# A change to a kernel

A Trainium2 kernel in raw Bass. Each change is traced through the code before it is run; then its result is given, and at the end why.

## The inputs

From the reference program:

~~~python
D_MODEL = 1024
BATCH = 1
SEQ = 256
DEPTH = 2
GRID_W = 64
CTX_LEN = 256
EPS = 1e-6
FOURIER_HEADS = 4
FOURIER_HEAD_DIM = D_MODEL // 8
FOURIER_WIDTH = FOURIER_HEADS * FOURIER_HEAD_DIM
HEAD_DIM = 64
N_Q_HEADS = (D_MODEL // 2) // HEAD_DIM
N_KV_HEADS = 2
GQA_GROUP = N_Q_HEADS // N_KV_HEADS
ATTN_WIDTH = N_Q_HEADS * HEAD_DIM
KV_WIDTH = N_KV_HEADS * HEAD_DIM
Q_END = FOURIER_WIDTH + ATTN_WIDTH
IN_WIDTH = Q_END + 2 * KV_WIDTH
MIX_WIDTH = FOURIER_WIDTH + ATTN_WIDTH
WINDOW = 128
BLOCK = 128
ROPE_THETA = 10000.0
POOL_WINDOWS = (2, 4, 8, 16)
POOL_GROUP = D_MODEL // len(POOL_WINDOWS)
FFN_HIDDEN = ((-(-8 * D_MODEL // 3)) + 255) // 256 * 256
N_EVEN = (DEPTH + 1) // 2
N_ODD = DEPTH // 2
DEPTH_2 = 1
DN_HEADS = 8
DN_HEAD_DIM = 128
DN_W = DN_HEADS * DN_HEAD_DIM
DN_CONV = 4
DN_CHUNK = 64
NSA_HEADS = 16
NSA_GROUPS = 4
NSA_REP = NSA_HEADS // NSA_GROUPS
NSA_HEAD_DIM = 64
NSA_W = NSA_HEADS * NSA_HEAD_DIM
NSA_KV_W = NSA_GROUPS * NSA_HEAD_DIM
NEG = -1e30
def setup_inputs(seed=0):
    out = dict(first_inputs(seed))
    for name, value in second_inputs(seed + 1).items():
        if name != "x":
            out[name + "_2"] = value
    return out
def setup_inputs(seed=0):
    import zlib
    import numpy as np
    out = dict(_drawn_inputs(seed))
    spreads = {}
    factors = {'ctx': 2.927,
     'norm_mix_g': 3.026,
     'attn_sink': 64.0,
     'norm_mix_2': 4.391,
     'dn_out_norm_2': 8.0,
     'nsa_q_norm_2': 8.0,
     'nsa_k_norm_cmp_2': 200.0,
     'nsa_k_norm_slc_2': 92.262,
     'nsa_k_norm_win_2': 34.4,
     'cmp_pos_k_2': 8.0,
     'cmp_pos_v_2': 29.736,
     'norm_mlp_2': 12.586}
    for name, (base, spread) in spreads.items():
        noise = np.random.default_rng([zlib.crc32(name.encode()), seed]).standard_normal(out[name].shape)
        drawn = base * np.exp(spread * noise) if base else spread * noise
        out[name] = __import__('jax').numpy.asarray(drawn.astype(out[name].dtype))
    for name, factor in factors.items():
        out[name] = (out[name] * factor).astype(out[name].dtype)
    return out
~~~

## The kernel

This version passes the check below. Parts that the changes do not touch are left out, as marked.

~~~python
from contextlib import ExitStack
import numpy as np
import concourse.bass as bass
from concourse import mybir
F32 = mybir.dt.float32
F32R = mybir.dt.float32r
ALU = mybir.AluOpType
ACT = mybir.ActivationFunctionType
AX = mybir.AxisListType.X
D = 1024
T = 256
KT = 8
EPS = 1e-6
# ... lines 14 to 25 left out
def weight_plan():
    p = []
    def add(name, n, size=SLOT, split=True, first=0):
        p.extend((name, first + i, size, split) for i in range(n))
# ... lines 30 to 40 left out
    for layer in range(2):
# ... lines 42 to 49 left out
        for j in range(11):
            add(f"w2_{layer}", 1, first=j)
            if ADA_DOWN[layer](j):
                of, i = next(rows)
                add(f"adaT{of}", 1, split=False, first=i)
        if layer == 0:
# ... lines 56 to 66 stand in the diff
    add("gn", 8)
    add("gd", 8)
# ... lines 69 to 101 left out
    def up(self, *steps):
        self.n += 1
        for s in steps:
            assert self.value.setdefault(s, self.n) == self.n, s
        return self.sem, 1
    def note(self, step):
        assert self.value.setdefault(step, self.n) == self.n, step
    def now(self):
        return self.sem, self.n
    def at(self, *step):
        step = step[0] if len(step) == 1 else step
        return self.sem, self.value[step] if self.counted else 0
# ... lines 114 to 116 left out
    def wait_ge(self, sem, value):
        if self.seen.get(id(sem), 0) < value:
            self.seen[id(sem)] = value
            self.eng.wait_ge(sem, value)
# ... lines 121 to 129 left out
    def take(self, *until):
        i = self.n % self.count
        self.n += 1
        before, self.until[i] = self.until[i], until
        return i, before
# ... lines 135 to 175 left out
    def take(self, name, ahead=AHEAD):
        n = self.unit
        c, o, size = UNITS[n]
        assert PLAN[c][0] == name, (name, PLAN[c])
        if o == 0:
            assert c == self.chunk, (name, c, self.chunk)
            self.chunk += 1
        self.unit += 1
        new = self.split_to(n)
        for k in range(n + 1, min(n + ahead + 1, len(UNITS))):
            if k >= self.split:
                if self.uheld[k % NUNIT] or not self.may_load(UNITS[k][0]):
                    break
                new += self.split_to(k)
        self.fetch()
        return n, new
    def done(self, n):
        self.uheld[n % NUNIT] = False
# ... lines 194 to 196 left out
PLAN, EXTRA = weight_plan()
NS = NSLOT + NEXTRA
def slots_of_plan():
    slot_of, earlier = [], []
# ... lines 201 to 226 left out
def program(nc, a):
    ctx = ExitStack()
    with ctx:
        area = [ctx]
        def sb(name, shape, dt=F32):
            return area[-1].enter_context(nc.sbuf_tensor("sb_" + name, shape, dt))
# ... lines 233 to 238 left out
        bank = [ctx.enter_context(nc.psum_tensor(f"bank{i}", [128, 512], F32)) for i in range(8)]
        RG, RO, RA = (0, 1, 2), (3, 7), (4, 5, 6)
        RGS, RAS = (0, 1), (2, 4, 5, 6)
        pe, act, dve, pool = Mark(sem("s_pe")), Mark(sem("s_act")), Mark(sem("s_dve")), Mark(sem("s_pool"))
        hi_done, lo_dve = Mark(sem("s_hi")), Mark(sem("s_lo_dve"))
        s_slot = [sem(f"s_slot{i}") for i in range(NS)]
        s_col, s_con0, s_x, s_c, s_ctx, s_con1, s_con2 = [sem(f"s_in{i}") for i in range(7)]
# ... lines 246 to 252 left out
        xh = sb("xh", [128, KT, T], F32R)
        xl = sb("xl", [128, KT, T], F32R)
        sq = sb("sq", [128, KT, T])
        tmp = sb("tmp", [128, 6, T])
        rs = sb("rs", [128, T])
        mods = sb("mods", [128, 2, 48])
        cmod = sb("cmod", [128, 16])
        scl = sb("scl", [128, 8, 8])
        gcol = sb("gcol", [128, 8])
        warm = sb("warm", [128, 1])
# ... lines 263 to 293 left out
        z8 = sb("z8", [128, 8, T])
        close()
        close()
        scope()
# ... lines 298 to 303 stand in the diff
        beta = sb("beta", [128, 2, 8])
        gg = sb("gg", [128, 2, 8])
        ea = sb("ea", [128, 8])
        gate = sb("gate", [128, 2, 48])
        gw = sb("gw", [128, 2, 2, 8])
        qg = sb("qg", [128, 8])
# ... lines 310 to 313 left out
        vsw = sb("vsw", [128, 2, 2, T])
        nv = sb("nv", [128, 2, 4, T])
# ... lines 316 to 321 left out
        kcv = sb("kcv", [128, 4, T])
# ... lines 323 to 332 left out
        z8b = sb("z8b", [128, 8, T])
# ... lines 334 to 351 left out
        def K(name, lo=0, hi=None):
            i, s, e = CON[name]
            return con[i][:, s + lo:(e if hi is None else s + hi)]
        def C(name, lo=0, hi=None):
            s, e = COLS[name]
            return col[:, s + lo:(e if hi is None else s + hi)]
        def flat(ap):
            return ap.rearrange("p a t -> p (a t)")
# ... lines 360 to 366 left out
        def unit_of(n):
            c, o, size = UNITS[n]
            return chunk(c)[:, o:o + size], whi[:, n % NUNIT, 0:size], wlo[:, n % NUNIT, 0:size]
        def lo_done(n):
            return lo_dve.at(n)
        ones, ident, blk = K("ones"), K("ident"), K("blk")
# ... lines 373 to 380 left out
        Wc = flat(R1[:, 12:16, :]).rearrange("p (h c) -> p h c", h=8)
        Wb = flat(R1[:, 16:24, :]).rearrange("p (n c) -> p n c", n=16)
# ... lines 383 to 388 stand in the diff
            return z[:, 4 * n:4 * n + 4, :]
# ... lines 390 to 394 left out
        def ps_of(step):
            return bank[bank_of.get(step, 0)]
        def ta_of(step):
            return tmp[:, act_tmp.get(step, 0), :]
        def tv_of(step):
            return tmp[:, 3 + dve_tmp.get(step, 0), :]
        def tensor_program(te):
            P, F = Waiter(te), Flow()
            turn, until_of = {}, {}
            def take(of, step, *until):
                b = of[turn.get(of, 0) % len(of)]
                turn[of] = turn.get(of, 0) + 1
                for mark, s in until_of.get(b, ()):
                    P.wait_ge(*mark.at(s))
                until_of[b] = until
                bank_of[step] = b
                return bank[b]
            def mm3(out, wh, wl, rh, rl, start, stop, skip=False):
                te.matmul(out, wh, rh, start=start, stop=False, skip_group_check=skip)
                te.matmul(out, wh, rl, start=False, stop=False, skip_group_check=skip)
                return te.matmul(out, wl, rh, start=False, stop=stop, skip_group_check=skip)
            def product(n, rh, rl, ready, out):
                _, hi, lo = unit_of(n)
# ... lines 418 to 424 left out
            def mean_square(norm, k):
# ... lines 426 to 432 stand in the diff
                take(RG, ("row", e), (act, ("row", e)))
# ... lines 434 to 558 left out
            for j in range(8):
                u, _ = F.take("mixout")
                ps = take(RG, ("mo", j), (dve, ("h", "ffn0", j)))
                product(u, ah, al, "a", ps[:, 0:T]).then_inc(*pe.up(("mo", j), ("unit", u)))
                if j > 0:
# ... lines 564 to 570 stand in the diff
                    of, _ = next(later)
                    F.used(F.raw(f"adaT{of}"))
                for j in range(NH0):
                    ps = take(RG, ("up", layer, j), (dve, ("prod", layer, j)))
                    for e in range(2):
                        u, _ = F.take(f"w13_{layer}")
                        product(u, xh, xl, norm, ps[:, e * T:(e + 1) * T]).then_inc(*pe.up(("up", layer, j, e), ("unit", u)))
                    if ADA_UP[layer](j):
                        ada_later()
# ... lines 580 to 586 stand in the diff
                            _, hi, lo = unit_of(u)
                            P.wait_ge(*lo_done(u))
                        P.wait_ge(*dve.at("hid", layer, k))
# ... lines 590 to 594 left out
                        if n % 8 == 7:
                            F.done(u)
                            if n % 16 == 15 and ADA_DOWN[layer](n // 16):
# ... lines 598 to 607 stand in the diff
                    _, hi, lo = unit_of(u)
                    P.wait_ge(*lo_done(u))
# ... lines 610 to 623 left out
            for j in range(8):
# ... lines 625 to 630 left out
                if j > 0:
                    mean_square("ffn1", j - 1)
# ... lines 633 to 654 stand in the diff
                    P.wait_ge(*act.at("f1sq", j - 1 + e))
                    end = te.matmul(ps[:, e * T:(e + 1) * T], blk, sq[:, (j - 1 + e) % 4, :], start=True, stop=True)
# ... lines 657 to 663 stand in the diff
                if j < 12 and j % 2 == 0 and j > 0:
                    f1_squares(j - 1)
# ... lines 666 to 752 left out
            def values2(e):
                two = [take(RG, ("vsw", e, t), (act, ("vsw", e, t))) for t in range(2)]
                for k in range(KT):
                    if k % 4 == 0:
                        u, _ = F.take("tm1")
                        _, hi, lo = unit_of(u)
                        P.wait_ge(*lo_done(u))
                    c = slice((k % 4) * T, (k % 4 + 1) * T)
                    for t in range(2):
                        q = slice(t * 128, (t + 1) * 128)
                        end = mm3(two[t][:, 0:T], xh[:, k, q], xl[:, k, q], hi[:, c], lo[:, c], k == 0, k == KT - 1)
# ... lines 764 to 770 stand in the diff
# ... lines 771 to 937 left out
            for j in range(8):
                u, _ = F.take("wout2")
                ps = take(RG, ("res", j), (dve, ("h", "mlp2", j)))
# ... lines 941 to 956 stand in the diff
                        _, hi, lo = unit_of(u)
                        P.wait_ge(*lo_done(u))
# ... lines 959 to 966 left out
        def scalar_program(sc):
            A, F = Waiter(sc), Flow()
            temps = Turns(3)
            def temp(step, *until):
                i, before = temps.take(*until)
                for mark, s in before:
                    A.wait_ge(*mark.at(s))
                act_tmp[step] = i
                return tmp[:, i, :]
            def split(units):
                for n in units:
                    x, hi, _ = unit_of(n)
# ... lines 979 to 982 left out
            def weights(name, ahead=AHEAD):
                n, new = F.take(name, ahead)
                split(new)
                F.done(n)
# ... lines 987 to 997 stand in the diff
            def upper(norm, shift, hi, free=None):
                if free:
                    A.wait_ge(*pe.at(free))
                for k in range(KT):
                    A.wait_ge(*dve.at("r", norm, k))
                    r = tv_of((norm, k))
                    if shift is not None:
                        sc.activation(hi[:, k, :], r, ACT.Identity, bias=shift[:, k:k + 1]).then_inc(*act.up(("xh", norm, k)))
                    else:
                        sc.activation(hi[:, k, :], r, ACT.Copy).then_inc(*act.up(("xh", norm, k)))
# ... lines 1008 to 1092 left out
            def swiglu(layer, norm, after, free):
# ... lines 1094 to 1117 left out
                for j in range(8):
                    for k in range(NH0):
                        if n % 8 == 0:
                            weights(f"w2_{layer}")
# ... lines 1122 to 1127 stand in the diff
            upper("mix1", mods[:, 1, 0:8], xh, ("x", "ffn0"))
# ... lines 1129 to 1135 left out
            for j in range(8):
                square("ffn1", j, h, dve.at("h", "ffn1", j), ("ms", "mix1"))
# ... lines 1138 to 1162 stand in the diff
                sc.activation(v2, v2, ACT.Sqrt).then_inc(*act.up(("hsd", j)))
            def f1(j):
                weights("f1")
                if j == 6:
# ... lines 1167 to 1177 stand in the diff
                    A.wait_ge(*pe.at("hs", (j - 4) // 2 * 2 + 1))
                sc.activation(sq[:, j % 4, :], ps, ACT.Square).then_inc(*act.up(("f1sq", j)))
                dst = nq[:, j, :] if j < 8 else ksw[:, j - 8, :]
# ... lines 1181 to 1212 left out
            def attn_tail(i):
# ... lines 1214 to 1219 left out
                if 0 <= i - 3 < N2:
                    aa, r, e = PAIRS2[i - 3]
                    j = aa * 4 + r
                    if e == 1:
                        A.wait_ge(*pe.at("npv", i - 3))
                        sc.activation(onh[:, j, :], ps_of(("no", j))[:, 0:T], ACT.Copy).then_inc(*act.up(("onh", j)))
            def values2(e):
# ... lines 1227 to 1235 stand in the diff
            compressed(0)
# ... lines 1237 to 1255 left out
            def f2_later(s):
# ... lines 1257 to 1266 left out
                if 16 <= j < 24:
                    A.wait_ge(*pe.at("vt", j))
                    sc.activation(vtm[:, j - 16, :, :].rearrange("p t d -> p (t d)"), ps_of(("vt", j))[:, 0:T], ACT.Copy, scale=0.5).then_inc(*act.up(("vt", j)))
# ... lines 1270 to 1276 stand in the diff
                        if j >= 8:
                            A.wait_ge(*pe.at("qks", (j - 8) // 2 * 2 + 1))
                        sc.activation(sq[:, j % 8, :], src, ACT.Square).then_inc(*act.up(("qksq", j)))
# ... lines 1280 to 1290 left out
            A.wait_ge(*pe.at("f2"))
            A.wait_ge(*dve.at("f2"))
            A.wait_ge(*pool.at("f2"))
# ... lines 1294 to 1302 stand in the diff
                    j = next(fillers)
                    if j >= 8:
# ... lines 1305 to 1312 stand in the diff
                    A.wait_ge(*dve.at("W", hd - 2))
                sc.activation(Ebuf[:, hd % 2, :], ps_of(("decay", hd))[:, 0:384], ACT.Exp).then_inc(*act.up(("decay", hd)))
# ... lines 1315 to 1356 left out
                    mixed(j - 1)
# ... lines 1358 to 1368 stand in the diff
                    A.wait_ge(*pe.at("block2"))
                    A.wait_ge(*dve.at("block2"))
                sc.activation(hh2[:, j, :], ta_of(("relu", j)), ACT.Copy).then_inc(*act.up(("mhh", j)))
# ... lines 1372 to 1384 left out
        def vector_program(ve):
            V, F = Waiter(ve), Flow()
            temps = Turns(3)
            def temp(step, until):
                i, before = temps.take((dve, until))
                for mark, s in before:
                    V.wait_ge(*mark.at(s))
                dve_tmp[step] = i
                return tmp[:, 3 + i, :]
# ... lines 1394 to 1398 left out
            def weights(name, ahead=AHEAD):
                n, new = F.take(name, ahead)
                split(new)
                F.done(n)
            def inverse_deviation(norm, r):
                V.wait_ge(*pe.at("ms", norm))
                ve.tensor_scalar(r[:, :], ps_of(("ms", norm))[:, 0:T], 1.0 / D, EPS, ALU.mult, ALU.add).then_inc(*dve.up(("var", norm)))
                V.wait_ge(*act.at("sd", norm))
                ve.reciprocal(r[:, :], r[:, :]).then_inc(*dve.up(("rs", norm)))
            def apply(norm, src, r, scale, shift, hi, lo):
                V.wait_ge(*dve.at("rs", norm))
                V.wait_ge(*dve.now())
                for k in range(KT + 1):
                    if k < KT:
                        ve.scalar_tensor_tensor(temp((norm, k), (norm, k)), src[:, k, :], scale[:, k:k + 1], r[:, :], ALU.mult, ALU.mult).then_inc(*dve.up(("r", norm, k)))
                    if k > 0:
                        V.wait_ge(*act.at("xh", norm, k - 1))
                        x, y = tv_of((norm, k - 1)), hi[:, k - 1, :].bitcast(F32)
                        if shift is not None:
                            ve.scalar_tensor_tensor(lo[:, k - 1, :], x, shift[:, k - 1:k], y, ALU.add, ALU.subtract).then_inc(*dve.up((norm, k - 1)))
                        else:
                            ve.tensor_tensor(lo[:, k - 1, :], x, y, ALU.subtract).then_inc(*dve.up((norm, k - 1)))
# ... lines 1421 to 1431 left out
            def scaled(i, gain, scale):
                ve.scalar_tensor_tensor(scl[:, i, :], scale, 1.0, gain, ALU.add, ALU.mult).then_inc(*dve.up())
            def residual(norm, j, step, gate):
# ... lines 1435 to 1440 stand in the diff
                V.wait_ge(*landed(c))
# ... lines 1442 to 1541 left out
            def swiglu(layer, norm, after, i):
# ... lines 1543 to 1559 left out
                    ve.tensor_tensor(r, r, ps_of(("up", layer, j))[:, T:2 * T], ALU.mult).then_inc(*dve.up(("prod", layer, j)))
# ... lines 1561 to 1567 left out
                for j in range(8):
                    for k in range(NH0):
# ... lines 1570 to 1572 left out
                            ada_later()
# ... lines 1574 to 1579 stand in the diff
            V.wait_ge(*dve.now())
            scaled(3, C("nm", 8, 16), mods[:, 1, 8:16])
            ve.tensor_tensor(gcol[:, :], mods[:, 1, 16:24], C("ps"), ALU.mult).then_inc(*dve.up("gcol"))
# ... lines 1583 to 1588 left out
            for j in range(8):
# ... lines 1590 to 1635 stand in the diff
                ve.reciprocal(v2, v2).then_inc(*dve.up())
                V.wait_ge(*dve.now())
                for i in (j - 1, j):
                    d = nq[:, i, :] if i < 8 else ksw[:, i - 8, :]
                    gain = qg[:, i:i + 1] if i < 8 else C("kns") if i < 10 else C("knw")
                    V.wait_ge(*act.at("f1", i))
# ... lines 1642 to 1647 stand in the diff
                    compressed_keys()
                if j == 10:
                    compressed_values()
                if j < 12 and j % 2 == 0 and j > 0:
                    f1_variance(j - 1)
# ... lines 1653 to 1659 stand in the diff
                    p = slice(64 * u, 64 * u + 64)
# ... lines 1661 to 1764 left out
            def attn_tail(i):
                if 0 <= i - 3 < N2:
                    aa, r, e = PAIRS2[i - 3]
                    j = aa * 4 + r
# ... lines 1769 to 1777 stand in the diff
# ... lines 1778 to 1806 left out
            def f2_later(s):
# ... lines 1808 to 1823 left out
                if 0 <= j < 24:
                    dst = qk[:, j, :] if j < 16 else sq[:, j % 8, :]
                    V.wait_ge(*act.at("f2", j))
# ... lines 1827 to 1841 stand in the diff
# ... lines 1842 to 1850 left out
            dve.note("f2")
# ... lines 1852 to 1868 stand in the diff
                m = hd % 2
                V.wait_ge(*dve.at("gg", 1))
# ... lines 1871 to 1899 left out
                ve.tensor_tensor(four(Xs, n), idb, heads4(ps_of(("first", n))), ALU.subtract).then_inc(*dve.up(("X", 0, n)))
# ... lines 1901 to 1949 left out
            def mixed(j):
                V.wait_ge(*act.at("mxh", j))
                ve.tensor_tensor(mxl[:, j, :], ta_of(("gd", j)), mxh[:, j, :].bitcast(F32), ALU.subtract).then_inc(*dve.up(("mx", j)))
# ... lines 1953 to 1958 stand in the diff
                V.wait_ge(*dve.now())
# ... lines 1960 to 1962 left out
# ... lines 1963 to 1973 stand in the diff
                    V.wait_ge(*pe.at("block2"))
                    V.wait_ge(*act.at("block2"))
                ve.tensor_tensor(hl2[:, j, :], ta_of(("relu", j)), hh2[:, j, :].bitcast(F32), ALU.subtract).then_inc(*dve.up(("mhid", j)))
            for j in range(NH2):
# ... lines 1978 to 1983 stand in the diff
            store(NH2 - 1)
            for j in range(8):
# ... lines 1986 to 1992 stand in the diff
# ... lines 1993 to 2061 left out
        for walk, _ in engines:
# ... lines 2063 to 2138 left out
    end = np.arange(15) * 16 + 31
# ... lines 2140 to 2159 left out
    sc = 1.0 / np.sqrt(256.0 * 128)
# ... lines 2161 to 2166 left out
        lo, hi = np.clip(t - w // 2, 0, 256), np.clip(t + w // 2, 0, 256)
# ... lines 2168 to 2251 left out
~~~

## The check

Each version is built for the chip and then run in the instruction-level simulator with its race detector on. The run must end, and the outputs must be finite and agree with the reference within bounds. A version can fail by a data race, a semaphore race, a deadlock, NaN or inf, wrong values, a read of memory that it has not written, or a refusal by the build. The simulator fills memory that was never written with NaN and refuses most reads of bytes that still belong to an earlier tile.

## Change 1, to the kernel above

~~~diff
--- before.py
+++ after.py
@@ -56,11 +56,12 @@
             add("poolw", 1)
             add("poolm", 1, split=False)
     extra.append((start, len(p), NEXTRA))
+    add("f1", 2)
     add("tm0", 1, 512)
-    for i, n in ((0, 4), (4, 2), (6, 2)):
+    for i, n in ((2, 2), (4, 2), (6, 2)):
         add("f1", n, first=i)
         if i < 6:
-            add("cw1", 2, split=False, first=i // 2)
+            add("cw1", 2, split=False, first=i - 2)
     add("tm1", 2)
     add("f2", 12)
     add("f3", 4)
@@ -298,6 +299,7 @@
         con[2] = sb("con2", [128, NCON[2]])
         vtm = sb("vtm", [128, 8, 2, 128])
         qk = sb("qk", [128, 16, T])
+        rcol = sb("rcol", [128, 2])
         onh = sb("onh", [128, 8, T], F32R)
         onl = sb("onl", [128, 8, T], F32R)
         gt = sb("gt", [128, 2, 64])
@@ -383,6 +385,7 @@
         Xs = flat(qk[:, 0:8, :]).rearrange("p (n c) -> p n c", n=16)
         Ys = flat(qk[:, 8:16, :]).rearrange("p (n c) -> p n c", n=16)
         Wl = flat(sq[:, :, :]).rearrange("p (n c) -> p n c", n=16)
+        sd2, ev, r1 = qk[:, 13, :], qk[:, 14, :], qk[:, 15, :]
         us = qk[:, 0:8, :].rearrange("p h (t d) -> p h t d", t=2)
         sq3 = R1[:, 16:22, :].rearrange("p (n e) t -> p n (e t)", n=3)
         def four(z, n):
@@ -426,7 +429,8 @@
                 if k == 0:
                     take(RA, ("ms", norm), (dve, ("var", norm)))
                 P.wait_ge(*act.at("sq", norm, k))
-                end = te.matmul(ps_of(("ms", norm))[:, 0:T], ones, sq[:, k, :], start=k == 0, stop=k == KT - 1)
+                squares = z8 if norm == "mix2" else sq
+                end = te.matmul(ps_of(("ms", norm))[:, 0:T], ones, squares[:, k, :], start=k == 0, stop=k == KT - 1)
                 if k == KT - 1:
                     end.then_inc(*pe.up(("ms", norm)))
             for e in range(2):
@@ -564,7 +568,7 @@
                     mean_square("ffn0", j - 1)
             mean_square("ffn0", 7)
             pe.note("layer0")
-            def swiglu(layer, norm, after):
+            def swiglu(layer, norm, *after):
                 F.past(EXTRA[2][0])
                 later = iter(ADA_LATER[layer])
                 def ada_later():
@@ -580,7 +584,7 @@
                 pe.note(("x", norm))
                 n = 0
                 for j in range(8):
-                    ps = take(RG, ("down", layer, j), (dve, ("h", after, j)))
+                    ps = take(RG, ("down", layer, j), (dve, ("h", after[0], j)))
                     for k in range(NH0):
                         if n % 8 == 0:
                             u, _ = F.take(f"w2_{layer}")
@@ -598,10 +602,10 @@
                                 ada_later()
                         n += 1
                     if j > 0:
-                        mean_square(after, j - 1)
-                mean_square(after, 7)
-                pe.note(("hid", layer))
+                        for what in after:
+                            mean_square(what, j - 1)
             swiglu(0, "ffn0", "mix1")
+            mean_square("mix1", 7)
             for g in range(4):
                 if g % 2 == 0:
                     u, _ = F.take("poolw", 1)
@@ -633,22 +637,26 @@
             F.used(c_pool)
             pe.note("poolm")
             mean_square("ffn1", 7)
-            swiglu(1, "ffn1", "fin")
-            pe.note("block1")
-            for k in range(KT):
-                mean_square("mix2", k)
-            u, _ = F.take("tm0")
-            _, hi, lo = unit_of(u)
-            P.wait_ge(*lo_done(u))
-            for t in range(2):
-                ps = take(RG, ("gt", t), (dve, ("gt", t)))
-                q = slice(t * 128, (t + 1) * 128)
-                for k in range(KT):
-                    P.wait_ge(*dve.at("mix2", k))
-                    c = slice(k * 64, (k + 1) * 64)
-                    end = mm3(ps[:, 0:64], xh[:, k, q], xl[:, k, q], hi[:, c], lo[:, c], k == 0, k == KT - 1)
-                end.then_inc(*pe.up(("gt", t), ("unit", u)) if t else pe.up(("gt", t)))
-            F.done(u)
+            swiglu(1, "ffn1", "fin", "mix2")
+            def by_tokens():
+                ps = take(RA, "rcol", (dve, "rcol"))
+                P.wait_ge(*dve.at("rs", "mix2"))
+                for t in range(2):
+                    end = te.transpose(ps[:, t * 128:(t + 1) * 128], rs[:, t * 128:(t + 1) * 128], ident)
+                end.then_inc(*pe.up("rcol"))
+            def gates2():
+                u, _ = F.take("tm0")
+                _, hi, lo = unit_of(u)
+                P.wait_ge(*lo_done(u))
+                for t in range(2):
+                    ps = take(RG, ("gt", t), (dve, ("gt", t)))
+                    q = slice(t * 128, (t + 1) * 128)
+                    for k in range(KT):
+                        P.wait_ge(*dve.at("mix2", k))
+                        c = slice(k * 64, (k + 1) * 64)
+                        end = mm3(ps[:, 0:64], xh[:, k, q], xl[:, k, q], hi[:, c], lo[:, c], k == 0, k == KT - 1)
+                    end.then_inc(*pe.up(("gt", t), ("unit", u)) if t else pe.up(("gt", t)))
+                F.done(u)
             def f1_squares(j):
                 ps = take(RA, ("hs", j), (dve, ("hvar", j)))
                 for e in range(2):
@@ -657,7 +665,7 @@
                 end.then_inc(*pe.up(("hs", j)))
             def f1(j):
                 u, _ = F.take("f1")
-                ps = take(RG, ("f1", j), (act, ("f1", j)))
+                ps = take(RG, ("f1", j), (act if j < 12 else dve, ("f1", j)))
                 product(u, xh, xl, "mix2", ps[:, 0:T]).then_inc(*pe.up(("f1", j), ("unit", u)))
                 if j == 6:
                     compressed2(0)
@@ -764,7 +772,16 @@
                     if k % 4 == 3:
                         end.then_inc(*pe.up(("unit", u), ("vsw", e)) if k == 7 else pe.up(("unit", u)))
                         F.done(u)
-            for j in (12, 13, 14, 15, 0, 1, 2, 3):
+            f1(12)
+            mean_square("mix2", 7)
+            mean_square("fin", 7)
+            pe.note("block1")
+            f1(13)
+            f1(14)
+            by_tokens()
+            f1(15)
+            gates2()
+            for j in (0, 1, 2, 3):
                 f1(j)
             hidden(0)
             f1(4)
@@ -941,16 +958,17 @@
                 product(u, mxh, mxl, "mx", ps[:, 0:T]).then_inc(*pe.up(("res", j), ("unit", u)))
                 if j > 0:
                     mean_square("mlp2", j - 1)
-            mean_square("mlp2", 7)
             pe.note("block2")
             F.past(len(PLAN))
             for j in range(NH2):
                 u, _ = F.take("up")
                 ps = take(RG, ("mup", j), (act, ("mup", j)))
                 product(u, xh, xl, "mlp2", ps[:, 0:T]).then_inc(*pe.up(("mup", j), ("unit", u)))
+                if j == 0:
+                    mean_square("mlp2", 7)
             n = 0
             for j in range(8):
-                ps = take(RG, ("mdown", j), (dve, ("out", j)))
+                ps = take(RG, ("mdown", j), (dve, ("mdown", j)))
                 for k in range(NH2):
                     if n % 8 == 0:
                         u, _ = F.take("down")
@@ -987,11 +1005,15 @@
             def square(norm, k, src, landed_, free):
                 if k == 0:
                     A.wait_ge(s_con0, 16)
-                    sc.activation(warm[:, :], ones[:, 0:1], ACT.Sqrt).then_inc(*act.up())
+                    if norm != "mlp2":
+                        sc.activation(warm[:, :], ones[:, 0:1], ACT.Sqrt).then_inc(*act.up())
                     if free:
                         A.wait_ge(*pe.at(free))
                 A.wait_ge(*landed_)
                 sc.activation(sq[:, k, :], src[:, k, :], ACT.Square).then_inc(*act.up(("sq", norm, k)))
+            def unnormed(norm, k, scale):
+                A.wait_ge(*dve.at("h", norm, k))
+                sc.activation(xh[:, k, :], h[:, k, :], ACT.Identity, scale=scale[:, k:k + 1]).then_inc(*act.up(("xh", norm, k)))
             def deviation(norm, r):
                 A.wait_ge(*dve.at("var", norm))
                 sc.activation(r[:, :], r[:, :], ACT.Sqrt).then_inc(*act.up(("sd", norm)))
@@ -1122,6 +1144,11 @@
                         if n % 16 == 15 and ADA_DOWN[layer](n // 16):
                             ada_later()
                         n += 1
+                    if layer == 1:
+                        if j == 0:
+                            A.wait_ge(*pe.at("x", norm))
+                        unnormed(after, j, scl[:, 5, :])
+                        sc.activation(z8[:, j, :], h[:, j, :], ACT.Square, scale=C("fg", j, j + 1)).then_inc(*act.up(("sq", "mix2", j)))
                     square(after, j, h, dve.at("h", after, j), ("ms", norm))
             swiglu(0, "ffn0", "mix1", "layer0")
             deviation("mix1", rs)
@@ -1138,25 +1165,24 @@
             F.used(c)
             swiglu(1, "ffn1", "fin", ("x", "mix1"))
             act.note("block1")
-            deviation("fin", rs)
-            for k in range(KT):
-                square("mix2", k, h, dve.at("h", "mix2", k), ("ms", "fin"))
-            deviation("mix2", rs)
-            upper("mix2", None, xh, ("x", "ffn1"))
+            A.wait_ge(*dve.at("var", "mix2"))
+            sc.activation(sd2, rs[:, :], ACT.Sqrt).then_inc(*act.up(("sd", "mix2")))
+            sc.activation(r1, r1, ACT.Sqrt).then_inc(*act.up(("sd", "fin")))
             A.wait_ge(*pe.at("block1"))
             A.wait_ge(*dve.at("block1"))
             sc.dma_start(con[2][:, :], a["con2"]).then_inc(s_con2, 16)
-            weights("tm0")
-            A.wait_ge(*dve.at("gt", 1))
-            sc.activation(beta[:, :, :], gt[:, :, 0:8], ACT.Tanh, scale=0.5).then_inc(*act.up("beta"))
-            sc.activation(gate[:, :, :], gt[:, :, 16:64], ACT.Tanh, scale=0.5).then_inc(*act.up("gate"))
-            A.wait_ge(*dve.at("dt"))
-            sc.activation(gw[:, 0, :, :], gt[:, :, 8:16], ACT.Abs).then_inc(*act.up())
-            A.wait_ge(*act.now())
-            sc.activation(gw[:, 0, :, :], gw[:, 0, :, :], ACT.Exp, scale=-1.0).then_inc(*act.up("dtexp"))
-            sc.activation(ea[:, :], C("alog"), ACT.Exp).then_inc(*act.up("ea"))
-            A.wait_ge(*dve.at("dt1"))
-            sc.activation(gw[:, 1, :, :], gw[:, 1, :, :], ACT.Ln).then_inc(*act.up("dtln"))
+            def gates2():
+                weights("tm0")
+                A.wait_ge(*dve.at("gt", 1))
+                sc.activation(beta[:, :, :], gt[:, :, 0:8], ACT.Tanh, scale=0.5).then_inc(*act.up("beta"))
+                sc.activation(gate[:, :, :], gt[:, :, 16:64], ACT.Tanh, scale=0.5).then_inc(*act.up("gate"))
+                A.wait_ge(*dve.at("dt"))
+                sc.activation(gw[:, 0, :, :], gt[:, :, 8:16], ACT.Abs).then_inc(*act.up())
+                A.wait_ge(*act.now())
+                sc.activation(gw[:, 0, :, :], gw[:, 0, :, :], ACT.Exp, scale=-1.0).then_inc(*act.up("dtexp"))
+                sc.activation(ea[:, :], C("alog"), ACT.Exp).then_inc(*act.up("ea"))
+                A.wait_ge(*dve.at("dt1"))
+                sc.activation(gw[:, 1, :, :], gw[:, 1, :, :], ACT.Ln).then_inc(*act.up("dtln"))
             def f1_deviation(j):
                 A.wait_ge(*dve.at("hvar", j))
                 v2 = flat(nv[:, 0, (j % 4) - 1:(j % 4) + 1, :])
@@ -1167,11 +1193,10 @@
                     compressed2()
                 if j < 12 and j % 2 == 0 and j > 0:
                     f1_deviation(j - 1)
+                if j >= 12:
+                    return
                 A.wait_ge(*pe.at("f1", j))
                 ps = ps_of(("f1", j))[:, 0:T]
-                if j >= 12:
-                    sc.activation(kcv[:, j - 12, :], ps, ACT.Copy).then_inc(*act.up(("f1", j)))
-                    return
                 if j < 4:
                     A.wait_ge(*pe.at("ms", "mix2"))
                 else:
@@ -1227,9 +1252,13 @@
                 weights("tm1")
                 weights("tm1")
                 A.wait_ge(*pe.at("vsw", e))
+                A.wait_ge(*dve.at("rcol"))
                 for t in range(2):
-                    sc.activation(vsw[:, e, t, :], ps_of(("vsw", e, t))[:, 0:T], ACT.Copy).then_inc(*act.up(("vsw", e, t)))
-            for j in (12, 13, 14, 15, 0, 1, 2, 3):
+                    sc.activation(vsw[:, e, t, :], ps_of(("vsw", e, t))[:, 0:T], ACT.Identity, scale=rcol[:, t:t + 1]).then_inc(*act.up(("vsw", e, t)))
+            for j in (12, 13, 14, 15):
+                f1(j)
+            gates2()
+            for j in (0, 1, 2, 3):
                 f1(j)
             hidden(0)
             f1(4)
@@ -1270,7 +1299,7 @@
                 j = s - 1
                 if 0 <= j < 24:
                     src = qk[:, j, :] if j < 16 else sq[:, j % 8, :]
-                    A.wait_ge(*dve.at("f2", j))
+                    A.wait_ge(*dve.at("taps", j))
                     sc.activation(temp(("f2", j), (dve, ("conv", j))), src, ACT.Tanh, scale=0.5).then_inc(*act.up(("f2", j)))
                     if j < 16:
                         A.wait_ge(*dve.at("conv", j))
@@ -1294,9 +1323,9 @@
             def gated(name, j):
                 weights(name)
                 weights(name)
-                A.wait_ge(*pe.at(name, j, 1))
+                A.wait_ge(*dve.at("gate", name, j))
                 sc.activation(temp((name, j), (dve, (name, j)) if name == "gn" else (dve, ("mx", j))),
-                              ps_of((name, j))[:, 0:T], ACT.Tanh, scale=0.5).then_inc(*act.up((name, j)))
+                              tv_of(("gate", name, j)), ACT.Tanh, scale=0.5).then_inc(*act.up((name, j)))
             fillers = iter(range(16))
             def fill(n=1):
                 for _ in range(n):
@@ -1305,8 +1334,8 @@
                         gated("gn", j - 8)
                         continue
                     weights("f3")
-                    A.wait_ge(*pe.at("zz", j))
-                    sc.activation(temp(("zz", j), (dve, ("zz", j))), ps_of(("zz", j))[:, 0:T], ACT.Tanh, scale=0.5).then_inc(*act.up(("zz", j)))
+                    A.wait_ge(*dve.at("z", j))
+                    sc.activation(temp(("zz", j), (dve, ("zz", j))), z8b[:, j, :], ACT.Tanh, scale=0.5).then_inc(*act.up(("zz", j)))
             def decay(hd):
                 A.wait_ge(*pe.at("decay", hd))
                 if hd >= 2:
@@ -1358,11 +1387,12 @@
             mixed(7)
             for j in range(8):
                 weights("wout2")
+                if j == 0:
+                    A.wait_ge(*pe.at("x", "mix2"))
+                unnormed("mlp2", j, C("nmlp"))
                 square("mlp2", j, h, dve.at("h", "mlp2", j), ("ms", "mix2"))
             act.note("block2")
             F.past(len(PLAN))
-            deviation("mlp2", rs)
-            upper("mlp2", None, xh, ("x", "mix2"))
             def store(j):
                 A.wait_ge(*dve.at("mprod", j))
                 if j == 0:
@@ -1435,6 +1465,9 @@
                 V.wait_ge(*pe.at(step, j) if isinstance(step, str) else pe.at(*step, j))
                 ve.scalar_tensor_tensor(h[:, j, :], ps_of((step, j) if isinstance(step, str) else (*step, j))[:, 0:T], gate, h[:, j, :],
                                         ALU.mult, ALU.add).then_inc(*dve.up(("h", norm, j)))
+            def lower(norm, k, scale, ready):
+                V.wait_ge(*act.at("xh", norm, k))
+                ve.scalar_tensor_tensor(xl[:, k, :], h[:, k, :], scale[:, k:k + 1], xh[:, k, :].bitcast(F32), ALU.mult, ALU.subtract).then_inc(*dve.up((ready, k)))
             V.wait_ge(s_col, 16)
             for i in range(4):
                 c = F.raw("adaT0")
@@ -1574,6 +1607,8 @@
                         n += 1
                     V.wait_ge(*m3)
                     residual(after, j, ("down", layer), mods[:, layer, 40 + j:41 + j])
+                    if layer == 1 and j > 0:
+                        lower(after, j - 1, scl[:, 5, :], "mix2")
             V.wait_ge(*m2)
             scaled(2, C("nf", 0, 8), mods[:, 0, 32:40])
             swiglu(0, "ffn0", "mix1", 2)
@@ -1590,46 +1625,57 @@
                 V.wait_ge(*dve.at("gcol"))
                 residual("ffn1", j, "pool", gcol[:, j:j + 1])
             F.used(c)
+            ve.tensor_tensor(scl[:, 5, :], C("fg"), C("nm2"), ALU.mult).then_inc(*dve.up("scl5"))
             swiglu(1, "ffn1", "fin", 4)
+            lower("fin", 7, scl[:, 5, :], "mix2")
             dve.note("block1")
-            inverse_deviation("fin", rs)
-            V.wait_ge(*dve.at("rs", "fin"))
-            for k in range(KT):
-                ve.scalar_tensor_tensor(h[:, k, :], h[:, k, :], C("fg")[:, k:k + 1], rs[:, :], ALU.mult, ALU.mult).then_inc(*dve.up(("h", "mix2", k)))
-            inverse_deviation("mix2", rs)
-            apply("mix2", h, rs, C("nm2"), None, xh, xl)
             V.wait_ge(*pe.at("block1"))
             V.wait_ge(*act.at("block1"))
-            weights("tm0")
-            for t in range(2):
-                V.wait_ge(*pe.at("gt", t))
-                ve.tensor_copy(gt[:, t, :], ps_of(("gt", t))[:, 0:64]).then_inc(*dve.up(("gt", t)))
-            V.wait_ge(*act.at("beta"))
-            ve.tensor_scalar(beta[:, :, :], beta[:, :, :], 1.0, 0.5, ALU.add, ALU.mult).then_inc(*dve.up("beta"))
-            V.wait_ge(*act.at("gate"))
-            ve.tensor_scalar(gate[:, :, :], gate[:, :, :], 1.0, 0.5, ALU.add, ALU.mult).then_inc(*dve.up("gate"))
-            V.wait_ge(*dve.at("gt", 1))
-            ve.tensor_tensor(gt[:, 0, 8:16], gt[:, 0, 8:16], C("dtb"), ALU.add).then_inc(*dve.up())
-            ve.tensor_tensor(gt[:, 1, 8:16], gt[:, 1, 8:16], C("dtb"), ALU.add).then_inc(*dve.up("dt"))
-            V.wait_ge(*act.at("dtexp"))
-            ve.tensor_scalar(gw[:, 1, :, :], gw[:, 0, :, :], 1.0, None, ALU.add).then_inc(*dve.up("dt1"))
-            V.wait_ge(*dve.at("dt"))
-            ve.tensor_scalar(gg[:, :, :], gt[:, :, 8:16], 0.0, None, ALU.max).then_inc(*dve.up())
-            V.wait_ge(*act.at("dtln"))
+            ve.tensor_scalar(r1, ps_of(("ms", "fin"))[:, 0:T], 1.0 / D, EPS, ALU.mult, ALU.add).then_inc(*dve.up(("var", "fin")))
+            ve.tensor_scalar(rs[:, :], ps_of(("ms", "mix2"))[:, 0:T], 1.0 / D, None, ALU.mult).then_inc(*dve.up())
             V.wait_ge(*dve.now())
-            ve.tensor_tensor(gg[:, :, :], gg[:, :, :], gw[:, 1, :, :], ALU.add).then_inc(*dve.up())
-            V.wait_ge(*act.at("ea"))
+            ve.scalar_tensor_tensor(rs[:, :], r1, EPS, rs[:, :], ALU.mult, ALU.add).then_inc(*dve.up(("var", "mix2")))
             V.wait_ge(*dve.now())
-            for t in range(2):
-                ve.scalar_tensor_tensor(gg[:, t, :], gg[:, t, :], -1.0, ea[:, :], ALU.mult, ALU.mult).then_inc(*dve.up(("gg", t)))
-            V.wait_ge(s_con2, 16)
-            ve.tensor_scalar(qg[:, :], K("invs"), C("qn"), None, ALU.mult).then_inc(*dve.up("qg"))
+            ve.tensor_scalar(ev, rs[:, :], EPS, None, ALU.mult).then_inc(*dve.up("ev"))
+            V.wait_ge(*act.at("sd", "mix2"))
+            V.wait_ge(*dve.at("ev"))
+            ve.reciprocal(rs[:, :], sd2).then_inc(*dve.up(("rs", "mix2")))
+            def gates2():
+                weights("tm0")
+                V.wait_ge(*pe.at("rcol"))
+                ve.tensor_copy(rcol[:, :], ps_of("rcol")[:, 0:T:128]).then_inc(*dve.up("rcol"))
+                V.wait_ge(*dve.now())
+                for t in range(2):
+                    V.wait_ge(*pe.at("gt", t))
+                    ve.tensor_scalar(gt[:, t, :], ps_of(("gt", t))[:, 0:64], rcol[:, t:t + 1], None, ALU.mult).then_inc(*dve.up(("gt", t)))
+                V.wait_ge(*act.at("beta"))
+                ve.tensor_scalar(beta[:, :, :], beta[:, :, :], 1.0, 0.5, ALU.add, ALU.mult).then_inc(*dve.up("beta"))
+                V.wait_ge(*act.at("gate"))
+                ve.tensor_scalar(gate[:, :, :], gate[:, :, :], 1.0, 0.5, ALU.add, ALU.mult).then_inc(*dve.up("gate"))
+                V.wait_ge(*dve.at("gt", 1))
+                ve.tensor_tensor(gt[:, 0, 8:16], gt[:, 0, 8:16], C("dtb"), ALU.add).then_inc(*dve.up())
+                ve.tensor_tensor(gt[:, 1, 8:16], gt[:, 1, 8:16], C("dtb"), ALU.add).then_inc(*dve.up("dt"))
+                V.wait_ge(*act.at("dtexp"))
+                ve.tensor_scalar(gw[:, 1, :, :], gw[:, 0, :, :], 1.0, None, ALU.add).then_inc(*dve.up("dt1"))
+                V.wait_ge(*dve.at("dt"))
+                ve.tensor_scalar(gg[:, :, :], gt[:, :, 8:16], 0.0, None, ALU.max).then_inc(*dve.up())
+                V.wait_ge(*act.at("dtln"))
+                V.wait_ge(*dve.now())
+                ve.tensor_tensor(gg[:, :, :], gg[:, :, :], gw[:, 1, :, :], ALU.add).then_inc(*dve.up())
+                V.wait_ge(*act.at("ea"))
+                V.wait_ge(*dve.now())
+                for t in range(2):
+                    ve.scalar_tensor_tensor(gg[:, t, :], gg[:, t, :], -1.0, ea[:, :], ALU.mult, ALU.mult).then_inc(*dve.up(("gg", t)))
+                V.wait_ge(s_con2, 16)
+                ve.tensor_scalar(qg[:, :], K("invs"), C("qn"), None, ALU.mult).then_inc(*dve.up("qg"))
             def f1_variance(j):
-                v2 = flat(nv[:, 0, (j % 4) - 1:(j % 4) + 1, :])
+                v2 = nv[:, 0, (j % 4) - 1:(j % 4) + 1, :]
                 V.wait_ge(*pe.at("hs", j))
                 if j > 1:
                     V.wait_ge(*dve.at("nq", j - 2))
-                ve.tensor_scalar(v2, ps_of(("hs", j))[:, :], 1.0 / 64, EPS, ALU.mult, ALU.add).then_inc(*dve.up(("hvar", j)))
+                V.wait_ge(*dve.at("ev"))
+                ve.scalar_tensor_tensor(v2, ps_of(("hs", j))[:, :].rearrange("p (e t) -> p e t", e=2), 1.0 / 64, ev.unsqueeze(1).to_broadcast([128, 2, T]),
+                                        ALU.mult, ALU.add).then_inc(*dve.up(("hvar", j)))
             def unit_rms(j):
                 v2 = flat(nv[:, 0, (j % 4) - 1:(j % 4) + 1, :])
                 V.wait_ge(*act.at("hsd", j))
@@ -1642,6 +1688,16 @@
                     ve.scalar_tensor_tensor(d, d, gain, nv[:, 0, i % 4, :], ALU.mult, ALU.mult).then_inc(*dve.up(("nq", i)))
             def f1(j):
                 weights("f1")
+                if j >= 12:
+                    V.wait_ge(*dve.at("rs", "mix2"))
+                    V.wait_ge(*pe.at("f1", j))
+                    ve.tensor_tensor(kcv[:, j - 12, :], ps_of(("f1", j))[:, 0:T], rs[:, :], ALU.mult).then_inc(*dve.up(("f1", j)))
+                if j == 0:
+                    V.wait_ge(*act.at("sd", "fin"))
+                    ve.reciprocal(r1, r1).then_inc(*dve.up(("rs", "fin")))
+                if 1 <= j < 9:
+                    V.wait_ge(*dve.at("rs", "fin"))
+                    ve.scalar_tensor_tensor(h[:, j - 1, :], h[:, j - 1, :], C("fg", j - 1, j), r1, ALU.mult, ALU.mult).then_inc(*dve.up(("normed", j - 1)))
                 if j < 12 and j % 2 and j > 1:
                     unit_rms(j - 2)
                 if j == 6:
@@ -1653,7 +1709,7 @@
             def blocks(e):
                 pos = C("posk" if e == 0 else "posv")
                 V.wait_ge(*pool.at("bk"))
-                V.wait_ge(*act.at("f1", 15))
+                V.wait_ge(*dve.at("f1", 15))
                 if e:
                     V.wait_ge(*pe.at("cw1", 1))
                 for u in range(2):
@@ -1769,9 +1825,10 @@
                     if e == 1:
                         V.wait_ge(*act.at("onh", j))
                         ve.tensor_tensor(onl[:, j, :], ps_of(("no", j))[:, 0:T], onh[:, j, :].bitcast(F32), ALU.subtract).then_inc(*dve.up(("on", j)))
-            V.wait_ge(*dve.at("qg"))
             for j in (12, 13, 14, 15):
                 f1(j)
+            gates2()
+            V.wait_ge(*dve.at("qg"))
             blocks(0)
             for j in (0, 1, 2, 3):
                 f1(j)
@@ -1827,15 +1884,17 @@
                     ve.scalar_tensor_tensor(dst, ta_of(("f2", j)), 1.0, dst, ALU.add, ALU.mult).then_inc(*dve.up(("conv", j)))
             def convolve(j):
                 dst = qk[:, j, :] if j < 16 else sq[:, j % 8, :]
-                ps = ps_of(("f2", j))
                 wcol = C("conv", 4 * j, 4 * j + 4)
+                y = temp(("f2", j), ("taps", j))
                 V.wait_ge(*pe.at("f2", j))
+                ve.tensor_tensor(y, ps_of(("f2", j))[:, 0:T], rs[:, :], ALU.mult).then_inc(*dve.up(("f2", j)))
                 if j >= 16:
                     V.wait_ge(*pe.at("qks", (j - 8) // 2 * 2 + 1))
-                ve.tensor_scalar(dst, ps[:, 0:T], wcol[:, 3:4], None, ALU.mult).then_inc(*dve.up())
+                V.wait_ge(*dve.now())
+                ve.tensor_scalar(dst, y, wcol[:, 3:4], None, ALU.mult).then_inc(*dve.up())
                 for d in range(1, 4):
                     V.wait_ge(*dve.now())
-                    ve.scalar_tensor_tensor(dst[:, d:T], ps[:, 0:T - d], wcol[:, 3 - d:4 - d], dst[:, d:T], ALU.mult, ALU.add).then_inc(*dve.up(*[("f2", j)] * (d == 3)))
+                    ve.scalar_tensor_tensor(dst[:, d:T], y[:, 0:T - d], wcol[:, 3 - d:4 - d], dst[:, d:T], ALU.mult, ALU.add).then_inc(*dve.up(*[("taps", j)] * (d == 3)))
             step = 2
             for j in range(24):
                 if STEPS2[j]:
@@ -1852,17 +1911,23 @@
             V.wait_ge(*pe.at("f2"))
             V.wait_ge(*act.at("f2"))
             V.wait_ge(*pool.at("f2"))
+            def gate2(name, j):
+                V.wait_ge(*pe.at(name, j, 1))
+                ve.tensor_tensor(temp(("gate", name, j), (name, j)), ps_of((name, j))[:, 0:T], rs[:, :], ALU.mult).then_inc(*dve.up(("gate", name, j)))
             fillers = iter(range(16))
             def fill(n=1):
                 for _ in range(n):
                     j = next(fillers)
                     if j < 8:
                         weights("f3")
+                        V.wait_ge(*pe.at("zz", j))
+                        ve.tensor_tensor(z8b[:, j, :], ps_of(("zz", j))[:, 0:T], rs[:, :], ALU.mult).then_inc(*dve.up(("z", j)))
                         V.wait_ge(*act.at("zz", j))
-                        ve.scalar_tensor_tensor(z8b[:, j, :], ta_of(("zz", j)), 1.0, ps_of(("zz", j))[:, 0:T], ALU.add, ALU.mult).then_inc(*dve.up(("zz", j)))
+                        ve.scalar_tensor_tensor(z8b[:, j, :], ta_of(("zz", j)), 1.0, z8b[:, j, :], ALU.add, ALU.mult).then_inc(*dve.up(("zz", j)))
                     else:
                         weights("gn")
                         weights("gn")
+                        gate2("gn", j - 8)
                         V.wait_ge(*act.at("gn", j - 8))
                         ve.scalar_tensor_tensor(mxn[:, j - 8, :], ta_of(("gn", j - 8)), 1.0, ps_of(("gn", j - 8))[:, T:2 * T], ALU.add, ALU.mult).then_inc(*dve.up(("gn", j - 8)))
             def sources(hd):
@@ -1953,6 +2018,7 @@
             for j in range(8):
                 weights("gd")
                 weights("gd")
+                gate2("gd", j)
                 r = ta_of(("gd", j))
                 V.wait_ge(*act.at("gd", j))
                 ve.scalar_tensor_tensor(r, r, 1.0, ps_of(("gd", j))[:, T:2 * T], ALU.add, ALU.mult).then_inc(*dve.up(("gd", j)))
@@ -1963,11 +2029,13 @@
             mixed(7)
             for j in range(8):
                 weights("wout2")
+                V.wait_ge(*dve.at("normed", 7))
                 residual("mlp2", j, "res", 0.5)
+                if j > 0:
+                    lower("mlp2", j - 1, C("nmlp"), "mlp2")
+            lower("mlp2", 7, C("nmlp"), "mlp2")
             dve.note("block2")
             F.past(len(PLAN))
-            inverse_deviation("mlp2", rs)
-            apply("mlp2", h, rs, C("nmlp"), None, xh, xl)
             def store(j):
                 V.wait_ge(*act.at("mhh", j))
                 if j == 0:
@@ -1978,6 +2046,12 @@
                 weights("up")
                 if j > 0:
                     store(j - 1)
+                if j == 1:
+                    V.wait_ge(*pe.at("ms", "mlp2"))
+                    V.wait_ge(*dve.at("gate", "gd", 7))
+                    ve.tensor_scalar(rs[:, :], ps_of(("ms", "mlp2"))[:, 0:T], 1.0 / D, EPS, ALU.mult, ALU.add).then_inc(*dve.up(("var", "mlp2")))
+                    V.wait_ge(*dve.now())
+                    ve.reciprocal(rs[:, :], rs[:, :]).then_inc(*dve.up(("rs", "mlp2")))
                 r = ta_of(("relu", j))
                 V.wait_ge(*act.at("mup", j))
                 ve.tensor_tensor(r, r, r, ALU.mult).then_inc(*dve.up(("mprod", j)))
@@ -1986,7 +2060,11 @@
                 for k in range(4):
                     weights("down")
                 V.wait_ge(*pe.at("mdown", j))
-                ve.tensor_tensor(h[:, j, :], h[:, j, :], ps_of(("mdown", j))[:, 0:T], ALU.add).then_inc(*dve.up(("out", j)))
+                y = temp(("mdown", j), ("out", j))
+                V.wait_ge(*dve.at("rs", "mlp2"))
+                ve.tensor_tensor(y, ps_of(("mdown", j))[:, 0:T], rs[:, :], ALU.mult).then_inc(*dve.up(("mdown", j)))
+                V.wait_ge(*dve.now())
+                ve.tensor_tensor(h[:, j, :], h[:, j, :], y, ALU.add).then_inc(*dve.up(("out", j)))
         def gpsimd_program(gp):
             G = Waiter(gp)
             def regions(before):
~~~

### Trace

1. Hunks in order.
- Plan: two `f1` chunks move ahead of `tm0`.
- New `rcol` [128, 2]; views `sd2, ev, r1` are `qk[:, 13..15]`.
- PE: `mean_square` reads `z8` for "mix2"; `swiglu` takes several norms; trip 7 moves out; `pe.note(("hid", layer))` goes; `by_tokens` and `gates2` appear; `f1(12)` precedes the last sums; "mlp2" sum 7 follows `up` 0.
- ACT: `unnormed` writes `xh`; `z8` takes squares; norms "fin", "mix2" and "mlp2" lose their `apply`; `kcv` leaves ACT; `vsw` is scaled; `gated` and `fill` read scaled copies.
- DVE: `lower` writes `xl`; a new variance chain; `kcv`, `gt`, f2, `z8b`, gates and `mdown` multiply by `rs`; `h` is normed inside `f1`.

2. Plan. Is the order still the one the engines take? Before: `tm0`, four `f1` chunks, `cw1` 0. Now: `f1` 0-1, `tm0`, `f1` 2-3, `cw1` `first=i - 2` = 0, `f1` 4-5, `cw1` 2, `f1` 6-7. Two units per chunk give f1(12..15) on chunks 0-1, then `tm0`, then f1(0..3). PE calls f1(12), 13, 14, 15, `gates2`, 0..3; ACT and DVE call the same order. The assert on `PLAN[c][0]` holds.

3. Algebra. With m1 = mean(h²), the first norm is r = 1/sqrt(m1+EPS). The second needs mean((h·fg)²)·r² + EPS, so the joint factor is 1/sqrt(m2 + EPS·(m1+EPS)). The code has `r1` = m1+EPS, `rs` = m2, then `r1 * EPS + rs`. It matches. Head norms of unscaled z need mean z² + EPS/rs², and `ev = rs * EPS` is taken before the reciprocal: right. For mlp2, squared relu makes the factor 1/(ms+EPS); `ve.reciprocal(rs)` without a root gives that.

4. Is every consumer of the unscaled `xh` rescaled? f1 q/k: by `ev`. f1 12..15: `rs` into `kcv`. `gt`: `rcol`, tokens on partitions. `vsw`: `rcol`. f2: `y = ps * rs` before the taps, which shift tokens, so scaling first is needed and done. f3, gn, gd: `rs`. None is missing among the printed ones.

5. swiglu(1) trips. ACT j=0 waits `pe.at("x", "ffn1")`, then `unnormed` waits `dve.at("h","fin",0)` and writes `xh[:,0]`; `z8[:,0]` and `sq[:,0]` follow. DVE j=1: `residual`, then `lower("fin", 0)` waits `act.at("xh","fin",0)`, so `h` and `scl[:,5]` are ordered through ACT. Trip 7: `lower("fin", 7)` after the loop ups ("mix2", 7). No cycle: ACT's `xh` j-1 needs only residual j-1, not PE's down j.

6. PSUM. `mean_square("fin",0)` and `("mix2",0)` take successive banks of RA = (4,5,6), released by ("var","fin") and ("var","mix2"). `rcol` takes the third if nothing comes between, with an older release. The groups sit in different banks, as the Trainium skill's PSUM page wants for open groups. `ada_later` in layer 1 takes no bank of RA.

7. Does PE's block1 form a cycle? `f1(12)` precedes `pe.note("block1")`, and DVE waits on block1 before its own `weights("f1")`; ACT waits `dve.at("var","mix2")`, later still. So the first f1 unit must be split ahead. `Flow.take` splits `n + 1 .. n + ahead`; the last w2 call, with default AHEAD, covers the next unit, which is now `f1` because of the plan move. `take("poolw", 1)` passes a special 1, which suggests a larger default. `may_load` is left out, so this closes on the printed loop only. With f1 unit 0 split, PE runs f1(12) once ("mix2", k) is counted, then both sums, and block1 follows. Unit f1(13) needs no earlier split.

8. `sq` reuse. ACT f1 j<4 waits `pe.at("ms","mix2")`, yet "fin" sum 7 comes later on PE. ACT has already waited `pe.at("block1")`, noted after both sums; closed.

9. `z8` shares addresses with the next scope. Its last read is mean_square("mix2", 7), before the block1 note. DVE writes `r1` only after waiting PE and ACT block1; ACT writes `sd2` after ("var","mix2"), which is later. `z8`'s earlier use is unprinted, but ACT's wait on ("x","ffn1") comes after the pool stage.

10. Variance chain. `r1`, `rs`, wait now, stt, wait now, `ev`; the reciprocal waits ACT's sqrt (reader of `rs`) and `ev`. ACT's in-place sqrt of `r1` follows ("var","mix2"), after DVE's read. DVE f1(0) waits ("sd","fin"). `ev` is last read at variance 11 and `r1` at f1(8); convolve(13..15) on DVE comes later. `sd2` is consumed at once.

11. `by_tokens`. `rs` is equal on all partitions since `ones` spreads the sum; the two transposes fill columns 0-127 and 128-255, and `0:T:128` picks columns 0 and 128: one value per token. fp32 in and out. `ident` is an early constant; its loading group is left out.

12. f1 on RG (0,1,2): f1(15) reuses f1(12)'s bank after `dve ("f1",12)`. DVE's f1(12) needs `rs`, available before `by_tokens`. `gates2` on DVE waits `rcol`, which PE issues before f1(15): no cycle. `f1_variance` has one PSUM input, [128,2,256], with `ev` broadcast from SBUF; legal. `blocks` now waits `dve.at("f1", 15)`.

13. `h` normed at j=1..8, slices 0..7; ("normed", 7) is waited before `residual("mlp2")`. ACT's last earlier reads of `h` precede ("sd","fin").

14. Temps. `y` in convolve is held until ("taps", j); f2's bank is freed at ("f2", j), after the sole PSUM read, and ACT now waits taps. `gate2`'s temp is held until (name, j), which follows ACT's read. `z8b` goes scaled copy, ACT tanh, in-place product, each waited.

15. Tail. PE: `up` 0, sum 7, `up` 1. DVE j=1 waits ("ms","mlp2"), and ("gate","gd",7) covers the last `rs` read. `mdown` is released by ("mdown", j), then `h + y` ups ("out", j). `xh` for mlp2 waits ("x","mix2"). Sum 7 falls after block2, but `sq` is an outer tensor, so `hh2` should not alias it.

16. Removed names: pe ("hid", layer), act ("f1", 12..15), act ("xh","mix2",k), dve ("h","mix2",k), dve ("r","mix2",k), dve ("r","mlp2",k), act ("sd","mlp2"). The printed waits on them are removed or retargeted (`f1`, `blocks`, `square`, `upper`, `apply`, `inverse_deviation`). Left-out code may name one; nothing printed does. `rcol` adds 8 bytes per partition.

17. Weighing. No fault stands on the printed lines. The riskiest new access is PE's read of f1 unit 0 before block1, closed by `for k in range(n + 1, min(n + ahead + 1, len(UNITS)))` with the plan's `add("f1", 2)` first. The next is `z8` in the closed scope, closed by the block1 waits. The residual doubt is a deadlock if the prefetch is barred. The forecast is a pass.

Verdict before the run: it passes the check (chance of passing: 80 in 100).

### Result

The version passed the check. It also gave the right result on a Trainium2 chip.

## Why change 1 passed

A near version failed with a data race:

~~~text
PsumBankConflict: PSUM bank conflict (core 0): DVE READ(bank3) and the earlier PE WRITE(bank3) both use PSUM bank 3, partitions 0-31, and nothing orders them: the earlier instruction is PE instruction #6139 and engine DVE is only synchronized with PE instructions through #6115.
Prior Instruction I-7322 :  PE Matmult out=[dt.float32@bank3_set+256:[[512, 128], [1, 256]]] in=[dt.float32r@sb_onh_set+1792:[[2048, 128], [1, 256]], dt.float32r@sb_wlo_set+2944:[[4096, 128], [1, 128]]] start_tensor_calc=False stop_tensor_calc=True tile_size=(128, 128) tile_position=(0, 0)  update:S[s_pe]++1
[cut]
~~~

From that version to this one:

~~~diff
--- before.py
+++ after.py
@@ -1913,5 +1913,5 @@
             V.wait_ge(*pool.at("f2"))
             def gate2(name, j):
-                V.wait_ge(*pe.at(name, j, 0))
+                V.wait_ge(*pe.at(name, j, 1))
                 ve.tensor_tensor(temp(("gate", name, j), (name, j)), ps_of((name, j))[:, 0:T], rs[:, :], ALU.mult).then_inc(*dve.up(("gate", name, j)))
             fillers = iter(range(16))
~~~

The rule is on the PSUM skill page and in the message: two engines on one bank and quadrant need an order, even at disjoint columns. It bites in `gate2`.

DVE reads `ps_of((name, j))[:, 0:T]`, while PE fills both halves of that bank. The line that keeps it right is `V.wait_ge(*pe.at(name, j, 1))`, the second half's count.

Before the change, ACT read this bank first, behind `A.wait_ge(*pe.at(name, j, 1))`, and DVE waited on ACT. The change gives the first read to DVE, and ACT's wait becomes `dve.at("gate", name, j)`, so DVE must hold the full wait itself.

The near version waited on `pe.at(name, j, 0)`. Its message shows the result: the PE write is at `bank3_set+256`, columns 256-511, from `sb_onh_set+1792` (slice 7) with `wlo`, the last product of the second half, probably of "gn". DVE was synchronized through #6115 and the write is #6139: 24 later, eight slices of three matmuls. The read of columns 0-255 is in the same bank 3.

No chip run of the near version is shown; the skill page says such an overlap raises `PSUM_COLLISION` and colliding readers mostly get wrong data.

The trace in hindsight. Step 1 has a false detail: it says under ACT that "fin", "mix2" and "mlp2" lose their `apply`, but `apply` is DVE's and only "mix2" and "mlp2" had it; ACT loses the calls of `deviation` and `upper`. Step 1 also lists `gt` as multiplied by `rs`, where the code uses `rcol`, as step 4 says. Neither bears on the verdict. The verdict rested on step 17's sum of closed checks. Step 14 came nearest the near version's fault: "`gate2`'s temp is held until (name, j)" looks at the SBUF temp only, and the trace never asks which half of the PSUM bank the new DVE read waits for. Steps 3, 4, 9, 10 and 12 close real risks by printed lines. Steps 7, 9, 11, 15 and 16 leaned on left-out lines (AHEAD and `may_load`, `z8`'s earlier use, the load of `ident`, the place of `hh2`, unseen waits); step 10's "variance 11" has its call unprinted too. The pass settles those doubts for this program, the feared prefetch deadlock included.

To carry over. When a change hands the first read of a PSUM bank to another engine, check that its wait covers every matmul still writing that bank, also those to columns it does not read.
